# A change to a kernel

A Trainium2 kernel in Tile for eight cores. Each change is traced through the code before it is run; then its result is given, and at the end why.

## The inputs

From the reference program:

~~~python
D_MODEL = 1024
BATCH = 1
SEQ = 256
DEPTH = 1
DEC_BATCH = 1
DEC_SEQ = 512
PAST_LEN = 128
GRID_W = 64
N_MEM = 256
ATT_HEADS = 8
ATT_KV_HEADS = 2
HEAD_DIM = 64
ATT_WIDTH = ATT_HEADS * HEAD_DIM
KV_WIDTH = ATT_KV_HEADS * HEAD_DIM
Q_BLOCK = 128
ROPE_THETA = 10000.0
ROPE_AXIS_DIM = HEAD_DIM // 2
CONV_WIDTH = D_MODEL - ATT_WIDTH
CONV_KSIZE = 31
MIX_WIDTH = ATT_WIDTH + CONV_WIDTH
IN_WIDTH = ATT_WIDTH + 2 * KV_WIDTH + 2 * CONV_WIDTH
MEM_HEADS = 4
MEM_HEAD_DIM = D_MODEL // MEM_HEADS
N_GROUPS = 4
EXPERTS_PER_GROUP = 8
N_EXPERTS = N_GROUPS * EXPERTS_PER_GROUP
TOP_K = 2
D_EXPERT = 256
LN_EPS = 1e-5
RMS_EPS = 1e-6
DEEPNORM_ALPHA = (2.0 * DEPTH) ** 0.25
DEEPNORM_BETA = (8.0 * DEPTH) ** -0.25
kernel_name = 'hybrid_bidir_encoder_gqa_conformer_hmoe'
~~~

The reference program's inputs, by name, type and shape, before any split over the cores:

~~~text
x_prompt: bfloat16 [1, 256, 1024]
x_sample: bfloat16 [1, 512, 1024]
mem_prompt: bfloat16 [1, 256, 1024]
mem_sample: bfloat16 [1, 256, 1024]
ln_in_g: bfloat16 [1024]
ln_in_b: bfloat16 [1024]
ln_mem_g: bfloat16 [1024]
ln_mem_b: bfloat16 [1024]
w_in: bfloat16 [1, 1024, 1792]
q_norm_g: bfloat16 [1, 64]
k_norm_g: bfloat16 [1, 64]
conv_w: bfloat16 [1, 31, 512]
conv_b: bfloat16 [1, 512]
conv_ln_g: bfloat16 [1, 512]
conv_ln_b: bfloat16 [1, 512]
w_mix_out: bfloat16 [1, 1024, 1024]
ln1_g: bfloat16 [1, 1024]
ln1_b: bfloat16 [1, 1024]
w_cq: bfloat16 [1, 1024, 1024]
w_ck: bfloat16 [1, 1024, 1024]
w_cv: bfloat16 [1, 1024, 1024]
w_co: bfloat16 [1, 1024, 1024]
ln2_g: bfloat16 [1, 1024]
ln2_b: bfloat16 [1, 1024]
w_router_g: bfloat16 [1, 1024, 4]
b_router_g: bfloat16 [1, 4]
w_router_e: bfloat16 [1, 4, 1024, 8]
b_router_e: bfloat16 [1, 4, 8]
w_e_gate: bfloat16 [1, 32, 1024, 256]
w_e_up: bfloat16 [1, 32, 1024, 256]
w_e_down: bfloat16 [1, 32, 256, 1024]
ln3_g: bfloat16 [1, 1024]
ln3_b: bfloat16 [1, 1024]
~~~

## The kernel

This version passes the check below. Parts that the changes do not touch are left out, as marked.

~~~python
from concourse.libnrt import PhysicalAddress, get_dma_mask_from_physical, logical_to_physical_core_id
import ml_dtypes
import numpy as np
from concourse import mybir
import concourse.bass as bass
BF = mybir.dt.bfloat16
F = mybir.dt.float32
I32 = mybir.dt.int32
A = mybir.AluOpType
AF = mybir.ActivationFunctionType
X = mybir.AxisListType.X
G8 = [list(range(8))]
ALPHA = 2.0 ** 0.25
NS = 48
MW = 448
W = 158
MESH = ("core_a", "core_b", "hbm")
def input_shard_spec():
    return {
        "w_ck": (None, None, MESH),
        "w_cv": (None, None, MESH),
        "mem_prompt": (None, MESH, None),
        "mem_sample": (None, MESH, None),
    }
def _tables():
    tab = np.zeros((8, 128, 132), np.float32)
    inv = 10000.0 ** (-np.arange(0, 32, 2, dtype=np.float32) / 32)
    for c in range(8):
# ... lines 29 to 31 left out
        ang = np.concatenate([(pos // 64)[:, None] * inv, (pos % 64)[:, None] * inv], -1).astype(np.float32)
        tab[c, :, 0:64] = np.repeat(np.cos(ang), 2, axis=1)
        s = np.repeat(np.sin(ang), 2, axis=1)
        s[:, 0::2] *= -1
        tab[c, :, 64:128] = s
        tab[c, :, 128] = float(c != 0)
        tab[c, :, 129] = float(c != 7)
        tab[c, 0:32, 130] = 1.0
        tab[c, 64:128, 130] = 1.0
    cst = np.zeros((128, 480), np.float32)
    cst[:, 0:128] = np.eye(128)
    cst[:, 128:256] = np.triu(np.ones((128, 128)), 1)
    cst[:, 256:352] = np.arange(96)[None]
    cst[:, 352:480] = 1.0
    return tab, cst.astype(ml_dtypes.bfloat16)
def kernel(tc, ins, outs):
    nc = tc.nc
    V, S, Gp, T = nc.vector, nc.scalar, nc.gpsimd, nc.tensor
    pid = nc.partition_id()
    tab_np, cst_np = _tables()
    tab_d = nc.inline_tensor(tab_np, name="tab")
    cst_d = nc.inline_tensor(cst_np, name="cst")
    xp, xs = ins["x_prompt"][0], ins["x_sample"][0]
    def act(out, in_, func=AF.Identity, **kw):
        return S.activation(out, in_, func, **kw)
    def a2a(dst, src, how, pat):
        with tc.collective(replica_groups=G8, shared_outs=[dst], sems=1) as cc:
            (recv,) = cc.sems
            cc.remote_dma_broadcast_einops(dst, src, remote_sem=recv, **{how: pat})
            cc.wait_inc(recv, 16, acquire=[dst])
    import contextlib
    with contextlib.ExitStack() as es:
# ... lines 64 to 69 left out
        def bank(dt=F, tag=None):
            tag = tag or ("s" if dt is F else "t")
            return pps[tag].tile([128, 512 if dt is F else 1024], dt, tag="b", name="bk")
        def fill(n, src):
            pw = bank(tag="s")
            for _ in range(n):
                T.matmul(pw[:, 0:src.shape[1]], lhsT=wu[:, 0:128], rhs=src, start=True, stop=True)
        tctr = [0]
        def st(shape, dt, name=None):
            tctr[0] += 1
            return cp.tile(shape, dt, name=f"{name or 't'}{tctr[0]}", tag=f"{name or 't'}{tctr[0]}")
        e2_cm = tc.sbuf_pool(name="e2", bufs=1, side="right")
        e2 = e2_cm.__enter__()
        ep_cm = tc.sbuf_pool(name="ep", bufs=1)
        ep = ep_cm.__enter__()
        xa = ep.tile([128, 1024], BF, name="xa")
        xb = ep.tile([96, 1024], BF, name="xb")
        cst = cp.tile([128, 480], BF, name="cst")
        tab = cp.tile([128, 132], F, name="tab")
        vr = cp.tile([72, 128], BF, name="vr")
        cwr = cp.tile([124, 128], BF, name="cwr")
        qg = cp.tile([128, 2, 64], BF, name="qg")
        mh = cp.tile([128, 16], F, name="mh")
        V.memset(xa[32:64, :], 0.0)
        V.memset(xb[64:96, :], 0.0)
        V.memset(mh[:], -0.5)
        row = {}
        r = 0
        vecs = ["ln_in_g", "ln_in_b", "ln_mem_g", "ln_mem_b", "ln1_g", "ln1_b", "ln2_g", "ln2_b",
                "conv_ln_g", "conv_ln_b"]
        for n in vecs:
            row[n] = r
            r += 4 if n.startswith("conv") else 8
        def load_vec(eng, n):
            v = ins[n]
            v = v[0] if len(v.shape) == 2 else v
            k = v.shape[0] // 128
            eng.dma_start(out=vr[row[n]:row[n] + k, :], in_=v.rearrange("(k p) -> k p", p=128))
        wq = ep.tile([128, 8, 768], BF, name="wq")
        wc = ep.tile([128, 8, 1024], BF, name="wc")
        wck = e2.tile([128, 8, 128], BF, name="wck")
        wcv = e2.tile([128, 8, 128], BF, name="wcv")
        wm = wp.tile([128, 8, 1024], BF, name="wm")
        wcq = wp.tile([128, 8, 1024], BF, name="wcq")
        w_in = ins["w_in"][0].rearrange("(k p) n -> p k n", p=128)
        w_mix = ins["w_mix_out"][0]
        Y = nc.sync
        S.dma_start(out=xb[0:32, :], in_=ins["mem_prompt"][0])
        Y.dma_start(out=xa[64:128, :], in_=xs[bass.ds(pid * 64, 64), :])
        S.dma_start(out=xb[32:64, :], in_=ins["mem_sample"][0])
# ... lines 120 to 124 left out
        S.dma_start(out=cst[:], in_=cst_d[:, :])
        load_vec(S, vecs[0])
        load_vec(S, vecs[1])
        S.dma_start(out=cwr[:], in_=ins["conv_w"][0].rearrange("t (c p) -> (t c) p", p=128))
        Y.dma_start(out=tab[:], in_=tab_d[bass.ds(pid, 1)].rearrange("o p c -> (o p) c"))
        cvb = cp.tile([1, 512], BF, name="cvb")
        wr = cp.tile([128, 8, 36], BF, name="wr")
        br = cp.tile([1, 36], BF, name="br")
        g3 = cp.tile([128, 1024], BF, name="g3")
        b3 = cp.tile([128, 1024], BF, name="b3")
# ... lines 135 to 146 left out
        def gate(t, src):
            V.tensor_copy(t, src)
        def gate_p(t, src):
            Gp.tensor_copy(t, src)
        def loads_1():
            for t, n in ((wck, "w_ck"), (wcv, "w_cv")):
                gate(t[:, :, 0:1], kvT[:, 0:8].unsqueeze(2))
                Y.dma_start(out=t[:], in_=ins[n][0].rearrange("(k p) n -> p k n", p=128))
            gate(wm[:, :, 0:1], kvT[:, 0:8].unsqueeze(2))
            for h in range(2):
                Y.dma_start(out=wm[64 * h:64 * h + 64, 0:4, :],
                            in_=w_mix[256 * h:256 * h + 256, :].rearrange("(i d) n -> d i n", d=64))
            for i in range(4, 8, 2):
                Y.dma_start(out=wm[:, i:i + 2, :], in_=w_mix.rearrange("(k p) n -> p k n", p=128)[:, i:i + 2, :])
            gate(wcq[:, :, 0:1], kvT[:, 0:8].unsqueeze(2))
            for i in range(0, 8, 2):
                Y.dma_start(out=wcq[:, i:i + 2, :], in_=ins["w_cq"][0].rearrange("(k p) n -> p k n", p=128)[:, i:i + 2, :])
        def loads_2():
            gate_p(wr[:, :, 0:1], mkv[:, 512:520].unsqueeze(2))
            gate_p(g3[:, 0:1], mkv[:, 512:513])
            gate_p(b3[:, 0:1], mkv[:, 512:513])
            gate_p(br[0:1, 0:36], mkv[0:1, 512:548])
            Y.dma_start(out=wr[:, :, 0:4], in_=ins["w_router_g"][0].rearrange("(k p) g -> p k g", p=128))
            for g in range(4):
                Y.dma_start(out=wr[:, :, 4 + 8 * g:12 + 8 * g], in_=ins["w_router_e"][0, g].rearrange("(k p) e -> p k e", p=128))
            Y.dma_start(out=br[:, 0:4], in_=ins["b_router_g"][0:1, :])
            Y.dma_start(out=br[:, 4:36], in_=ins["b_router_e"].rearrange("o g e -> o (g e)"))
            Y.dma_start(out=g3[:], in_=ins["ln3_g"][:, :].to_broadcast([128, 1024]))
            Y.dma_start(out=b3[:], in_=ins["ln3_b"][:, :].to_broadcast([128, 1024]))
        ident, tri, iota, ones = cst[:, 0:128], cst[:, 128:256], cst[:, 256:352], cst[:, 352:480]
        identf = cp.tile([128, 128], F, name="identf")
        V.tensor_copy(identf[:], ident)
        wu = cp.tile([128, 512], BF, name="wu")
        V.memset(wu[:], 0.0)
        wu2 = cp.tile([128, 512], BF, name="wu2")
        V.memset(wu2[:], 0.0)
        def warm_after(n, src):
            S.copy(wu2[0:src.shape[0], 0:1], src)
            fill(n, wu2[:])
        warm = cp.tile([1, 2], F, name="warm")
        act(warm[:], mh[0:1, 0:2], AF.Tanh)
        vT = cp.tile([128, 32], F, name="vT")
        vT2 = cp.tile([128, 40], F, name="vT2")
        cwT = cp.tile([128, 124], F, name="cwT")
        hcl = cp.tile([128, 8], F, name="hcl")
        dg = e2.tile([128, 124, 128], BF, name="dg")
        def diag_pool(i0, i1):
            Gp.affine_select(out=dg[:, i0:i1, :], in_=cwT[:, i0:i1].unsqueeze(2).broadcast_to([128, i1 - i0, 128]),
                             pattern=[[0, i1 - i0], [-1, 128]], compare_op=A.is_equal, fill=0.0, base=0, channel_multiplier=1)
        def diag_act(i0, i1):
            for i in range(i0, i1):
                S.mul(dg[:, i, :], ident, cwT[:, i:i + 1])
        def late_vecs():
            V.tensor_copy(vT2[:], pv3[:, 32:72])
            V.tensor_scalar(out=hcl[:], in0=vT2[:, 32:40], scalar1=0.5 / ALPHA, scalar2=None, op0=A.mult)
        def vt(n, k):
            c = row[n] + k
            return vT[:, c:c + 1] if c < 32 else vT2[:, c - 32:c - 31]
        def ln_stats(halves, n, eps=1e-5, warm=0):
            p = n
            s6 = st([128, 12], F, "s6")
            for i, hf in enumerate(halves):
                V.bn_stats(out=s6[0:p, 6 * i:6 * i + 6], in_=hf)
                if warm and i == 0:
                    warm_after(warm, s6[0:p, 0:1])
            mv = st([128, 2], F, "mv")
            V.bn_aggr(out=mv[0:p, :], in_=s6[0:p, :])
            ve = st([128, 1], F, "ve")
            V.tensor_scalar(out=ve[0:p, :], in0=mv[0:p, 1:2], scalar1=eps, scalar2=None, op0=A.add)
            rs = st([128, 1], F, "rs")
            Gp.tensor_tensor(out=rs[0:p, :], in0=ve[0:p, :], in1=mh[0:p, 0:1], op=A.pow)
            return mv, rs
        def ln_apply(halves, n, dst, mv, rs):
            p = n
            nm = st([128, 1], F, "nm")
            V.scalar_tensor_tensor(out=nm[0:p, :], in0=mv[0:p, 0:1], scalar=-1.0, in1=rs[0:p, :], op0=A.mult, op1=A.mult)
            act(dst[0:p, 512:1024], halves[1], scale=rs[0:p, :], bias=nm[0:p, :])
            V.tensor_scalar(out=dst[0:p, 0:512], in0=halves[0], scalar1=mv[0:p, 0:1], scalar2=rs[0:p, :],
                            op0=A.subtract, op1=A.mult)
        def ln(halves, n, dst, eps=1e-5, warm=0):
            mv, rs = ln_stats(halves, n, eps, warm)
            if dst is not None:
                ln_apply(halves, n, dst, mv, rs)
            return mv, rs
        def tevac(i, out, in_, gname, bname, k):
            if i % 2:
                act(out, in_, scale=vt(gname, k), bias=vt(bname, k))
            else:
                V.tensor_scalar(out=out, in0=in_, scalar1=vt(gname, k), scalar2=vt(bname, k), op0=A.mult, op1=A.add)
        xha = ep.tile([128, 1024], F, name="xha")
        xhb = ep.tile([96, 1024], F, name="xhb")
        hTh = ep.tile([128, 8, 30], BF, name="hTh")
        hTa = cp.tile([128, 8, 128], BF, name="hTa")
        hT = hTa
        mT = ep.tile([128, 8, 64], BF, name="mT")
        pst = tc.manual_schedule(engines={mybir.EngineType.PE, mybir.EngineType.DVE, mybir.EngineType.Pool, mybir.EngineType.Activation})
        pst.__enter__()
        fill(18, wu[:])
        pv1, pv2 = bank(BF), bank(BF)
        T.transpose(pv1[:, 0:124], cwr[:], ident[0:124, 0:124])
        T.transpose(pv2[:, 0:32], vr[0:32, :], ident[0:32, 0:32])
        fill(10, wu[:])
        xah, xbh = [[t[:, 0:512], t[:, 512:1024]] for t in (xa, xb)]
        mva, rsa = ln_stats(xah, 128)
        ln_apply(xah, 128, xha, mva, rsa)
        mvb, rsb = ln_stats(xbh, 96)
        V.tensor_copy(vT[:], pv2[:, 0:32])
        V.tensor_scalar(out=cwT[:], in0=pv1[:, 0:124], scalar1=0.5, scalar2=None, op0=A.mult)
        diag_pool(0, 10)
        pa = [bank(tag="h"), bank(tag="h")]
        for k in range(8):
            T.transpose(pa[k // 4][:, (k % 4) * 128:(k % 4 + 1) * 128], xha[:, k * 128:(k + 1) * 128], identf[:])
        for k in (0, 4, 1, 5, 2, 6, 3, 7):
            tevac(k // 4, hT[:, k, :], pa[k // 4][:, (k % 4) * 128:(k % 4 + 1) * 128], "ln_in_g", "ln_in_b", k)
        ln_apply(xbh, 96, xhb, mvb, rsb)
        for s0, c2 in ((32, 129), (49, 128)):
            V.tensor_scalar(out=hT[:, :, s0:s0 + 15], in0=hT[:, :, s0:s0 + 15], scalar1=tab[:, c2:c2 + 1], scalar2=None, op0=A.mult)
        diag_act(20, 27)
        tA = cp.tile([128, 2, 64], F, name="tA")
        tB = cp.tile([128, 2, 32, 2], F, name="tB")
        for i in (1, 0):
            Gp.tensor_tensor(out=tA[:, i, :], in0=tab[:, 0:64], in1=qg[:, i, :], op=A.mult)
            for o in range(2):
                Gp.tensor_tensor(out=tB[:, i, :, o], in0=tab[:, 64:128].rearrange("p (i o) -> p i o", o=2)[:, :, o],
                                 in1=qg[:, i, :].rearrange("p (i o) -> p i o", o=2)[:, :, 1 - o], op=A.mult)
        diag_pool(10, 20)
        zq, zk = bank(), bank()
        for k in range(8):
            T.matmul(zk[:, 0:256], lhsT=hT[:, k, :], rhs=wq[:, k, 512:768], start=k == 0, stop=k == 7)
            T.matmul(zq[:], lhsT=hT[:, k, :], rhs=wq[:, k, 0:512], start=k == 0, stop=k == 7)
        pz = [bank(), bank(), bank(tag="h"), bank(tag="h")]
        for c in range(4):
            T.matmul(pz[c][:, 0:2 * W], lhsT=wu[0:1, 0:128], rhs=wu[0:1, 0:2 * W], start=True, stop=False, skip_group_check=True)
        def glu_in(c, k, o, n, src):
            for s in range(2):
                T.matmul(pz[c][:, s * W + o:s * W + o + n], lhsT=wc[:, k, s * 512 + c * 128:s * 512 + (c + 1) * 128], rhs=src,
                         start=False, stop=False, skip_group_check=True)
        def glu_main(k):
            for c in range(4):
                glu_in(c, k, 0, 128, hT[:, k, :])
        def rope(z, nh, ti, out_ap, nm, between=None):
            sq = ep.tile([128, nh, 64], F, name="sq" + nm, tag="rt" + nm)
            act(sq[:], z, AF.Square)
            if nh == 2:
                diag_act(27, 31)
            ss = ep.tile([128, nh], F, name="ss" + nm)
            V.reduce_sum(out=ss[:], in_=sq[:], axis=X)
            V.tensor_scalar(out=ss[:], in0=ss[:], scalar1=1.0 / 64, scalar2=1e-6, op0=A.mult, op1=A.add)
            rs = ep.tile([128, nh], F, name="rs" + nm)
            if between:
                between()
            Gp.tensor_tensor(out=rs[:], in0=ss[:], in1=mh[:, 0:nh], op=A.pow)
            zn = ep.tile([128, nh, 64], F, name="zn" + nm)
            t2 = ep.tile([128, nh, 32, 2], F, name="t2" + nm, tag="rt" + nm)
            for o in range(2):
                V.tensor_tensor(out=t2[:, :, :, o], in0=z.rearrange("p h (i o) -> p h i o", o=2)[:, :, :, 1 - o],
                                in1=tB[:, ti, :, o].unsqueeze(1).broadcast_to([128, nh, 32]), op=A.mult)
            V.tensor_tensor(out=zn[:], in0=z, in1=tA[:, ti, :].unsqueeze(1).broadcast_to([128, nh, 64]), op=A.mult)
            V.tensor_tensor(out=zn[:], in0=zn[:], in1=t2[:].rearrange("p h i o -> p h (i o)"), op=A.add)
            for h0 in range(0, nh, 4):
                n = min(nh, 4)
                dst = out_ap if nh == 2 else out_ap[:, h0 // 4]
                V.tensor_tensor(out=dst, in0=zn[:, h0:h0 + n], in1=rs[:, h0:h0 + n].unsqueeze(2).broadcast_to([128, n, 64]), op=A.mult)
            return sq, rs
        pbh = bank(tag="t")
        for k in range(8):
            T.transpose(pbh[:, k * 32:(k + 1) * 32], xhb[64:96, k * 128:(k + 1) * 128], identf[64:96, 64:96])
        glu_main(0)
        glu_main(1)
        kr = ep.tile([128, 2, 64], BF, name="kr")
        vv = ep.tile([128, 128], BF, name="vv")
        S.copy(vv[:], zk[:, 128:256])
        rope(zk[:, 0:128].rearrange("p (h d) -> p h d", d=64), 2, 1, kr[:], "k")
        hl = ep.tile([128, 8, 30], F, name="hl")
        g0, b0 = row["ln_in_g"], row["ln_in_b"]
        V.tensor_tensor(out=hl[:], in0=pbh[:, 0:256].rearrange("p (k c) -> p k c", c=32)[:, :, 0:30],
                        in1=vT[:, g0:g0 + 8].unsqueeze(2).broadcast_to([128, 8, 30]), op=A.mult)
        V.tensor_tensor(out=hTh[:], in0=hl[:], in1=vT[:, b0:b0 + 8].unsqueeze(2).broadcast_to([128, 8, 30]), op=A.add)
        for o in range(2):
            V.tensor_scalar(out=hTh[:, :, 15 * o:15 * o + 15], in0=hTh[:, :, 15 * o:15 * o + 15], scalar1=tab[:, 128 + o:129 + o],
                            scalar2=None, op0=A.mult)
        pk = bank(BF)
        T.transpose(pk[:, 128:256], vv[:], ident)
        T.transpose(pk[:, 0:128], kr[:].rearrange("p h d -> p (h d)"), ident)
        glu_main(2)
        glu_main(3)
        pbm = bank(tag="t")
        for k in range(8):
            T.transpose(pbm[:, k * 64:(k + 1) * 64], xhb[0:64, k * 128:(k + 1) * 128], identf[0:64, 0:64])
        glu_main(4)
        glu_main(5)
        for k in range(6):
            for c in range(4):
                glu_in(c, k, 128, 30, hTh[:, k, :])
        kvT = ep.tile([128, 256], BF, name="kvT")
        kva = e2.tile([128, 8, 2, 128], BF, name="kva")
        mTa = e2.tile([128, 8, 512], BF, name="mTa")
        kvav = kva[:].rearrange("p r a t -> p r (a t)")
        def mid_rope():
            V.tensor_copy(kvT[:], pk[:, 0:256])
            cc.remote_dma_broadcast_einops(kvav, kvT[:], remote_sem=r1, repeat="R p f -> S p R f")
            for k in range(8):
                tevac(k // 4, mT[:, k, :], pbm[:, k * 64:(k + 1) * 64], "ln_mem_g", "ln_mem_b", k)
            loads_1()
        with tc.collective(replica_groups=G8, shared_outs=[kvav, mTa[:]], sems=2) as cc:
            r1, r2 = cc.sems
            qs = ep.tile([128, 4, 2, 64], BF, name="qs")
            sqq, rsq = rope(zq[:].rearrange("p (h d) -> p h d", d=64), 8, 0, qs[:].rearrange("p i g d -> p g i d"), "q", mid_rope)
            cc.remote_dma_broadcast_einops(mTa[:], mT[:].rearrange("p k t -> p (k t)"), remote_sem=r2, repeat="R p f -> S p R f")
            for i in range(34, 124, 10):
                diag_pool(i, i + 10)
            diag_act(31, 34)
            cc.wait_inc(r1, 16, acquire=[kvav])
            cc.wait_inc(r2, 16, acquire=[mTa[:]])
        uT = e2.tile([128, 4, 286], BF, name="uT")
        for c in range(4):
            for k in (6, 7):
                glu_in(c, k, 0, 128, hT[:, k, :])
                glu_in(c, k, 128, 30, hTh[:, k, :])
            th = ep.tile([128, W], F, name=f"th{c}")
            act(th[:], pz[c][:, W:2 * W], AF.Tanh, scale=0.5)
            V.scalar_tensor_tensor(out=uT[:, c, 15:143], in0=th[:, 0:128], scalar=1.0, in1=pz[c][:, 0:128], op0=A.add, op1=A.mult)
            V.scalar_tensor_tensor(out=uT[:, c, :].rearrange("p (b t) -> p b t", t=143)[:, :, 0:15],
                                   in0=th[:, 128:W].rearrange("p (b t) -> p b t", t=15), scalar=1.0,
                                   in1=pz[c][:, 128:W].rearrange("p (b t) -> p b t", t=15), op0=A.add, op1=A.mult)
        pv3 = bank(BF)
        T.transpose(pv3[:, 0:72], vr[:], ident[0:72, 0:72])
        late_vecs()
        pst.__exit__(None, None, None)
        pst = tc.manual_schedule(engines={mybir.EngineType.PE})
        pst.__enter__()
        pq = bank(BF)
        for i in range(4):
            T.transpose(pq[:, i * 128:(i + 1) * 128], qs[:, i].rearrange("p g d -> p (g d)"), ident)
        qTs = e2.tile([128, 4, 64], BF, name="qTs")
        qTp = e2.tile([128, 4, 32], BF, name="qTp")
        pqv = pq[:, 0:512].rearrange("p (i t) -> p i t", t=128)
        S.copy(qTs[:], pqv[:, :, 64:128])
        V.tensor_copy(qTp[:], pqv[:, :, 0:32])
        ep_cm.__exit__(None, None, None)
        lp = es.enter_context(tc.sbuf_pool(name="lp", bufs=1, reuse_waits="tile"))
        wco = lp.tile([128, 8, 1024], BF, name="wco")
        for i in range(0, 8, 2):
            Y.dma_start(out=wco[:, i:i + 2, :], in_=ins["w_co"][0].rearrange("(k p) n -> p k n", p=128)[:, i:i + 2, :])
        vTs = e2.tile([128, 8, 64], BF, name="vTs")
        vTp = e2.tile([128, 8, 32], BF, name="vTp")
        V.tensor_copy(vTs[:], kva[:, :, 1, 64:128])
        V.tensor_copy(vTp[:], kva[:, :, 1, 0:32])
        vs = e2.tile([128, 6, 128], BF, name="vs")
        def v_rows():
            pvs = bank(BF)
            for j in range(4):
                T.transpose(pvs[:, j * 128:(j + 1) * 128], vTs[:, 2 * j:2 * j + 2, :].rearrange("p r t -> p (r t)"), ident)
            for j in range(2):
                T.transpose(pvs[:, (4 + j) * 128:(5 + j) * 128], vTp[:, 4 * j:4 * j + 4, :].rearrange("p r t -> p (r t)"), ident)
            V.tensor_copy(vs[:].rearrange("p j d -> p (j d)"), pvs[:, 0:768])
        catT = cp.tile([128, 8, 128], BF, name="catT")
# ... lines 404 to 406 left out
        def softmax(ps, n, scale, nm):
            m = st([128, 1], F, "m")
            V.reduce_max(out=m[:], in_=ps, axis=X)
            V.tensor_scalar(out=m[:], in0=m[:], scalar1=-scale, scalar2=None, op0=A.mult)
            sm = st([128, 1], F, "sm")
            P = e2.tile([128, n], BF, name="P" + nm)
            act(P[:], ps, AF.Exp, scale=scale, bias=m[:], accum_out=sm[:])
            V.reciprocal(sm[:], sm[:])
            V.tensor_scalar(out=P[:], in0=P[:], scalar1=sm[:], scalar2=None, op0=A.mult)
            return P
        U = []
# ... lines 418 to 421 left out
        def att_S(u):
            g, pr = U[u]
            sl = slice(64 * g, 64 * g + 64)
            ps = bank()
            if pr < 2:
                n = 512
                T.matmul(ps[:], lhsT=qTs[sl, 2 * pr:2 * pr + 2, :].rearrange("p i t -> p (i t)"), rhs=kva[sl, :, 0, 64:128], start=True, stop=True)
            else:
                n = 256
                T.matmul(ps[:, 0:256], lhsT=qTp[sl].rearrange("p i t -> p (i t)"), rhs=kva[sl, :, 0, 0:32], start=True, stop=True)
            uP[u] = softmax(ps[:, 0:n], n, 0.125, f"{g}{pr}")
        def att_T(u):
            g, pr = U[u]
            nj = 4 if pr < 2 else 2
            pt = bank(BF)
            for j in range(nj):
                T.transpose(pt[:, j * 128:(j + 1) * 128], uP[u][:, j * 128:(j + 1) * 128], ident)
            PT = e2.tile([128, nj * 128], BF, name=f"PT{g}{pr}")
            if pr % 2:
                S.copy(PT[:], pt[:, 0:nj * 128])
            else:
                V.tensor_copy(PT[:], pt[:, 0:nj * 128])
            uPT[u] = PT
        def att_PV(u):
            g, pr = U[u]
            sl = slice(64 * g, 64 * g + 64)
            j0, nj = (0, 4) if pr < 2 else (4, 2)
            dst = patv[sl, 2 * pr:2 * pr + 2, 64:128] if pr < 2 else patv[sl, :, 0:32]
            for j in range(nj):
                T.matmul(dst, lhsT=vs[:, j0 + j, sl], rhs=uPT[u][:, j * 128:(j + 1) * 128], start=j == 0, stop=j == nj - 1)
        mkv = e2.tile([128, 1024], BF, name="mkv")
        mvT = e2.tile([128, 512], BF, name="mvT")
        mv8 = mTa[:].rearrange("p r (k s t) -> p r k s t", k=8, s=2)
        def mem_k():
            pK = bank()
            for s in range(2):
                for k in range(8):
                    T.matmul(pK[:, s * 256:(s + 1) * 256], lhsT=wck[:, k, :], rhs=mv8[:, :, k, s, :], start=k == 0, stop=k == 7)
            V.tensor_copy(mkv[:, 0:512], pK[:])
        pV = []
        def mem_v(s):
            if s == 0:
                pV.append(bank())
            for k in range(8):
                T.matmul(pV[0][:, s * 256:(s + 1) * 256], lhsT=wcv[:, k, :], rhs=mv8[:, :, k, s, :], start=k == 0, stop=k == 7)
            if s:
                S.copy(mvT[:], pV[0][:])
        def mem_vt():
            pV2 = bank(BF)
            for j in range(4):
                T.transpose(pV2[:, j * 128:(j + 1) * 128], mvT[:, j * 128:(j + 1) * 128], ident)
            S.copy(mkv[:, 512:1024], pV2[:, 0:512])
        pc = bank(tag="h")
        def conv(i0, i1):
            if i0 == 0:
                T.matmul(pc[:], lhsT=ones[0:1, :], rhs=cvb[:], start=True, stop=False, skip_group_check=True)
            for i in range(i0, i1):
                t, c = i // 4, i % 4
                T.matmul(pc[:, c * 128:(c + 1) * 128], lhsT=uT[:, c, t:t + 128], rhs=dg[:, i, :],
                         start=False, stop=i == 123, skip_group_check=True)
        cs = cp.tile([128, 12], F, name="cs")
        xcn = e2.tile([128, 512], BF, name="xcn")
        xc = e2.tile([128, 4, 128], F, name="xc")
        thc = e2.tile([128, 4, 128], F, name="thc")
        def conv_norm():
            V.bn_stats(out=cs[:, 0:6], in_=pc[:])
            V.bn_aggr(out=cs[:, 6:8], in_=cs[:, 0:6])
            V.tensor_scalar(out=cs[:, 8:9], in0=cs[:, 7:8], scalar1=1e-5, scalar2=None, op0=A.add)
            Gp.tensor_tensor(out=cs[:, 9:10], in0=cs[:, 8:9], in1=mh[:, 0:1], op=A.pow)
            V.scalar_tensor_tensor(out=cs[:, 10:11], in0=cs[:, 6:7], scalar=-1.0, in1=cs[:, 9:10], op0=A.mult, op1=A.mult)
            act(xcn[:], pc[:], scale=cs[:, 9:10], bias=cs[:, 10:11])
        def conv_act():
            pct = [bank(BF), bank(BF)]
            for c in range(4):
                T.transpose(pct[c % 2][:, c // 2 * 128:(c // 2 + 1) * 128], xcn[:, c * 128:(c + 1) * 128], ident)
            for c in range(4):
                V.tensor_scalar(out=xc[:, c, :], in0=pct[c % 2][:, c // 2 * 128:(c // 2 + 1) * 128], scalar1=hcl[:, c:c + 1],
                                scalar2=hcl[:, 4 + c:5 + c], op0=A.mult, op1=A.add)
                act(thc[:, c, :], xc[:, c, :], AF.Tanh, scale=ALPHA)
                V.scalar_tensor_tensor(out=catT[:, 4 + c, :], in0=thc[:, c, :], scalar=1.0, in1=xc[:, c, :], op0=A.add, op1=A.mult)
        for u in range(3):
            att_S(u)
# ... lines 504 to 523 left out
        V.tensor_scalar(out=catT[:, 0:4, 64:128], in0=patv[:, :, 64:128], scalar1=1 / ALPHA, scalar2=None, op0=A.mult)
        S.mul(catT[:, 0:4, 0:32], patv[:, :, 0:32], 1 / ALPHA)
        mkva = wp.tile([128, 8, 1024], BF, name="mkva")
        a2a(mkva[:], mkv[:], "repeat", "R p f -> S p R f")
        eg = lp.tile([128, 4, 8, 256], BF, name="eg")
        eu = lp.tile([128, 4, 8, 256], BF, name="eu")
        for t in (eg, eu):
            gate_p(t[:, :, 0, 0:1], mkv[:, 512:516].unsqueeze(2))
        loads_2()
        for g in range(4):
            nc.sync.dma_start(out=eg[:, g], in_=ins["w_e_gate"][0, bass.ds(pid + 8 * g, 1)].rearrange("o (k p) n -> p (o k) n", p=128))
            nc.sync.dma_start(out=eu[:, g], in_=ins["w_e_up"][0, bass.ds(pid + 8 * g, 1)].rearrange("o (k p) n -> p (o k) n", p=128))
        def project(lT, w, resT):
            ps = [bank(tag="h"), bank(tag="h")]
            for k0 in (0, 4):
                for n in range(2):
                    for k in range(k0, k0 + 4):
                        T.matmul(ps[n][:], lhsT=lT[:, k, :], rhs=w[:, k, n * 512:(n + 1) * 512], start=k == 0, stop=k == 7,
                                 skip_group_check=True)
                    if k0 == 0:
                        for k in range(4):
                            T.matmul(ps[n][:, k * 128:(k + 1) * 128], lhsT=resT[:, 4 * n + k, :], rhs=ident, start=False, stop=False,
                                     skip_group_check=True)
            return ps
        def norm_T(ps, gname, bname, nm):
            xh = cp.tile([128, 1024], BF, name="xh" + nm)
            ln([ps[0][:], ps[1][:]], 128, xh, eps=1e-5 / ALPHA ** 2, warm=9)
            hTn = cp.tile([128, 8, 128], BF, name="hT" + nm)
            pt = [bank(BF), bank(BF)]
            for k in range(8):
                T.transpose(pt[k % 2][:, k // 2 * 128:(k // 2 + 1) * 128], xh[:, k * 128:(k + 1) * 128], ident)
            for k in range(8):
                tevac(k, hTn[:, k, :], pt[k % 2][:, k // 2 * 128:(k // 2 + 1) * 128], gname, bname, k)
            return xh, hTn, hTn
        e2_cm.__exit__(None, None, None)
        lp2 = es.enter_context(tc.sbuf_pool(name="lp2", bufs=1, reuse_waits="tile"))
        ed = lp2.tile([128, 4, 2, 1024], BF, name="ed")
# ... lines 561 to 564 left out
        qc = cp.tile([128, 8, 128], BF, name="qc")
        for hh in range(2):
            pq = bank()
            for m in range(4):
                mm = hh * 4 + m
                for k in range(8):
                    T.matmul(pq[:, m * 128:(m + 1) * 128], lhsT=wcq[:, k, mm * 128:(mm + 1) * 128], rhs=h1T[:, k, :],
                             start=k == 0, stop=k == 7)
            if hh:
                S.copy(qc[:, 4:8, :].rearrange("p m t -> p (m t)"), pq[:])
            else:
                V.tensor_copy(qc[:, 0:4, :].rearrange("p m t -> p (m t)"), pq[:])
        Kv = mkva[:, :, 0:512].rearrange("p r (s m) -> p r s m", s=2)
        Vv = mkva[:, :, 512:1024].rearrange("p r (s j d) -> p r s j d", s=2, j=2)
        xoT = cp.tile([128, 8, 128], BF, name="xoT")
# ... lines 580 to 583 left out
        for ti in range(3):
# ... lines 585 to 598 left out
            P = cp.tile([128, 256], BF, name=f"Pc{ti}")
            act(P[:], ps[:, 0:256], AF.Exp, scale=1.0 / 16, bias=m[:], accum_out=sm[:])
            V.reciprocal(sm[:], sm[:])
            V.tensor_scalar(out=P[:], in0=P[:], scalar1=sm[:], scalar2=None, op0=A.mult)
            xP.append(P)
        fill(4, wu[:])
        for ti in range(3):
            units, s, t0 = xu[ti]
            P = xP[ti]
            pt = bank(BF)
            for j in range(2):
                T.transpose(pt[:, j * 128:(j + 1) * 128], P[:, j * 128:(j + 1) * 128], ident)
            PT = cp.tile([128, 256], BF, name=f"PTc{ti}")
            V.tensor_copy(PT[:], pt[:, 0:256])
            fill(1, wu[:])
            for h, p0, n in units:
                for dh in range(2):
                    c = 2 * h + dh
                    for j in range(2):
                        T.matmul(pxv[c // 4][:, c % 4, t0:t0 + n], lhsT=Vv[:, c, s, j, :],
                                 rhs=PT[:, j * 128 + p0:j * 128 + p0 + n], start=j == 0, stop=j == 1)
        fill(3, wu[:])
        for i in range(2):
            V.tensor_scalar(out=xoT[:, 4 * i:4 * i + 4, 64:128], in0=pxv[i][:, :, 64:128], scalar1=1 / ALPHA, scalar2=None, op0=A.mult)
# ... lines 623 to 631 left out
        T.matmul(pl[:, 0:36], lhsT=ones[0:1, :], rhs=br[:], start=False, stop=True)
        fill(6, wu[:])
        gm = cp.tile([128, 4], F, name="gm")
        V.reduce_max(out=gm[:, 0:1], in_=pl[:, 0:4], axis=X)
        V.tensor_scalar(out=gm[:, 1:2], in0=gm[:, 0:1], scalar1=-1.0, scalar2=None, op0=A.mult)
        eg4 = cp.tile([128, 4], F, name="eg4")
        act(eg4[:], pl[:, 0:4], AF.Exp, bias=gm[:, 1:2], accum_out=gm[:, 2:3])
        oh = cp.tile([128, 4], F, name="oh")
        V.tensor_scalar(out=oh[:], in0=pl[:, 0:4], scalar1=gm[:, 0:1], scalar2=None, op0=A.is_ge)
        em = cp.tile([128, 4, 8], F, name="em")
        V.tensor_tensor(out=em[:], in0=pl[:, 4:36].rearrange("p (g e) -> p g e", e=8),
                        in1=oh[:].unsqueeze(2).broadcast_to([128, 4, 8]), op=A.mult)
        el = cp.tile([128, 8], F, name="el")
        V.reduce_sum(out=el[:], in_=em[:].rearrange("p g e -> p e g"), axis=X)
        t8 = cp.tile([128, 8], F, name="t8")
        V.max(out=t8[:], in_=el[:])
        nv = cp.tile([128, 4], F, name="nv")
        V.tensor_scalar(out=nv[:, 0:1], in0=t8[:, 0:1], scalar1=-1.0, scalar2=None, op0=A.mult)
        ee = cp.tile([128, 8], F, name="ee")
        act(ee[:], el[:], AF.Exp, bias=nv[:, 0:1])
        M = cp.tile([128, 8], F, name="M")
        V.tensor_scalar(out=M[:], in0=el[:], scalar1=t8[:, 1:2], scalar2=tab[:, 130:131], op0=A.is_ge, op1=A.mult)
        Mb = cp.tile([128, 8], BF, name="Mb")
        V.tensor_copy(Mb[:], M[:])
        pp8 = bank()
        T.matmul(pp8[:, 0:8], lhsT=tri, rhs=Mb[:], start=True, stop=True)
        T.matmul(pp8[:, 8:16], lhsT=ones, rhs=Mb[:], start=True, stop=True)
        fill(3, wu[:])
        pos = cp.tile([128, 8], F, name="pos")
        V.tensor_scalar(out=pos[:], in0=M[:], scalar1=-1000.0, scalar2=1000.0, op0=A.mult, op1=A.add)
        V.tensor_tensor(out=pos[:], in0=pos[:], in1=pp8[:, 0:8], op=A.add)
        sel = [cp.tile([128, 8, NS], BF, name=f"sel{i}") for i in range(2)]
        def mksel(i):
            V.tensor_tensor(out=sel[i][:], in0=iota[:, i * NS:(i + 1) * NS].unsqueeze(1).broadcast_to([128, 8, NS]),
                            in1=pos[:].unsqueeze(2).broadcast_to([128, 8, NS]), op=A.is_equal)
        mksel(0)
        cnt = cp.tile([128, 1], F, name="cnt")
        V.reduce_max(out=cnt[:], in_=pp8[:, 8:16], axis=X)
        gid = cp.tile([128, 4], F, name="gid")
        gidb = cp.tile([128, 128], BF, name="gidb")
        V.tensor_tensor(out=gid[:], in0=oh[:], in1=iota[:, 0:4], op=A.mult)
        gidr = cp.tile([128, 1], F, name="gidr")
        V.reduce_sum(out=gidr[:], in_=gid[:], axis=X)
        V.tensor_scalar(out=gidb[:], in0=ones, scalar1=gidr[:], scalar2=None, op0=A.mult)
        def moe_pass(i, yr, pool, mid=None):
            msg = pool.tile([128, 8, MW], BF, name=f"msg{i}", tag="m_msg")
            selv = sel[i][:].rearrange("p r c -> p (r c)")
            V.memset(msg[:, :, 9 * NS:MW], 0.0)
            V.tensor_copy(msg[:, :, 9 * NS:9 * NS + 1], cnt[:].unsqueeze(1).broadcast_to([128, 8, 1]))
            for k in range(9):
                pg = bank(tag="sh"[k % 2])
# ... lines 683 to 686 left out
                if k < 8:
                    tevac(k, o, pgv, "ln2_g", "ln2_b", k)
                else:
                    V.tensor_copy(o, pgv)
            if i == 0:
                fill(10, msg[:, 0, 0:MW])
                pst.__exit__(None, None, None)
            rm = pool.tile([128, 8, MW], BF, name=f"rm{i}", tag=f"m_rm{i}")
            a2a(rm[:], msg[:], "rearrange", "R p S f -> S p R f")
            rmv = rm[:, :, 0:9 * NS].rearrange("p r (k j c) -> p k j r c", k=9, j=3)
            gd = pool.tile([128, 3, 8, 16], BF, name=f"gd{i}")
            V.tensor_copy(gd[:], rmv[:, 8])
            gdf = gd[:].rearrange("p j r c -> p (j r c)")
            H = pool.tile([128, 4, 2, 384], BF, name=f"H{i}", tag=f"m_H{i}")
            if mid:
                mid(rm, 0)
            for e in range(4):
                if mid and e == 2:
                    mid(rm, 1)
                for f in range(2):
# ... lines 707 to 710 left out
                    th = pool.tile([128, 384], F, name=f"th{i}{e}{f}", tag=f"mth{i}{f}")
                    act(th[:], p1[:, 0:384], AF.Tanh, scale=0.5)
                    V.scalar_tensor_tensor(out=th[:], in0=th[:], scalar=1.0, in1=p1[:, 0:384], op0=A.add, op1=A.mult)
                    um = pool.tile([128, 384], F, name=f"um{i}{e}{f}", tag=f"mum{i}{f}")
                    V.scalar_tensor_tensor(out=um[:], in0=gdf, scalar=float(e), in1=p2[:, 0:384], op0=A.is_equal, op1=A.mult)
                    V.tensor_tensor(out=H[:, e, f, :], in0=th[:], in1=um[:], op=A.mult)
            y = pool.tile([128, 3, 1024], BF, name=f"y{i}", tag=f"m_y{i}")
            with tc.collective(replica_groups=G8, shared_outs=[yr[:, j] for j in range(3)], sems=3) as cc:
                for j in range(3):
                    for n in range(2):
# ... lines 721 to 725 left out
                        if n:
                            S.copy(y[:, j, n * 512:(n + 1) * 512], py[:])
                        else:
                            V.tensor_copy(y[:, j, n * 512:(n + 1) * 512], py[:])
                    cc.remote_dma_broadcast_einops(yr[:, j], y[:, j], remote_sem=cc.sems[j], rearrange="R (S c) f -> S (R c) f")
                if i == 0:
                    fill(3, y[:, 2, 512:1024])
                for j in range(3):
                    cc.wait_inc(cc.sems[j], 16, acquire=[yr[:, j]])
            return rm
        yr = [fp.tile([128, 3, 1024], BF, name=f"yr{i}") for i in range(2)]
        oall = fp.tile([128, 2, 7, 512], BF, name="oall")
        ex = fp.tile([128, 1024], BF, name="ex")
        V.memset(ex[:], 0.0)
        state = {}
        def mid(rm, ph):
            if ph == 0:
                fl = cp.tile([1, 1], F, name="fl")
                fi = cp.tile([1, 1], I32, name="fi")
# ... lines 745 to 747 left out
                wt = cp.tile([128, 8], F, name="wt")
                V.scalar_tensor_tensor(out=wt[:], in0=ee[:], scalar=1.0, in1=M[:], op0=A.mult, op1=A.mult)
                dn = cp.tile([128, 2], F, name="dn")
# ... lines 751 to 755 left out
                swT = [mp.tile([128, 3, 128], BF, name=f"swT{i}") for i in range(2)]
                for i in range(2):
                    sw = mp.tile([128, 3, 8, 16], BF, name=f"sw{i}")
# ... lines 759 to 788 left out
        of = fp.tile([128, 512], F, name="of")
        ob = [fp.tile([128, 512], BF, name=f"ob{n}") for n in range(2)]
# ... lines 791 to 822 left out
~~~

## The check

Each version is built for the chip and then run in the instruction-level simulator with its race detector on. The run must end, and the outputs must be finite and agree with the reference within bounds. A version can fail by a data race, a semaphore race, a deadlock, NaN or inf, wrong values, a read of memory that it has not written, or a refusal by the build. The simulator fills memory that was never written with NaN and refuses most reads of bytes that still belong to an earlier tile. Tile gives a tile its slot at its first write; tiles of one tag take their slots in the order in which the code first writes them, while other ready work may be reordered; a deadlock over slots is found when the kernel is built. The race detector takes semaphore waits and drains, with what follows from them, as order. Queue order serves between TensorE's matmuls and transposes, except in the row-tile case below; on another engine it does not order a compute instruction's write after an earlier compute instruction's read, whatever the distance. It also counts as data races, when nothing orders them, two engines on one PSUM bank and 32-partition quadrant, reads included; two matmuls from different row tiles of one tiling mode into one bank and quadrant; and two Pool instructions in which different Q7 cores both read or both write the same 16 partitions, the cores being counted from each operand's start partition. A wait on an engine's compute instruction covers its earlier compute instructions. Most reads of SBUF or PSUM bytes last written under another tensor's name are refused, padding included.

## Change 1, to the kernel above

~~~diff
--- before.py
+++ after.py
@@ -198,6 +198,7 @@
                 S.mul(dg[:, i, :], ident, cwT[:, i:i + 1])
         def late_vecs():
             V.tensor_copy(vT2[:], pv3[:, 32:72])
+            V.tensor_copy(vT[:, 16:32], pv3[:, 16:32])
             V.tensor_scalar(out=hcl[:], in0=vT2[:, 32:40], scalar1=0.5 / ALPHA, scalar2=None, op0=A.mult)
         def vt(n, k):
             c = row[n] + k
@@ -242,25 +243,23 @@
         pst = tc.manual_schedule(engines={mybir.EngineType.PE, mybir.EngineType.DVE, mybir.EngineType.Pool, mybir.EngineType.Activation})
         pst.__enter__()
         fill(18, wu[:])
-        pv1, pv2 = bank(BF), bank(BF)
-        T.transpose(pv1[:, 0:124], cwr[:], ident[0:124, 0:124])
-        T.transpose(pv2[:, 0:32], vr[0:32, :], ident[0:32, 0:32])
-        fill(10, wu[:])
+        pv2 = bank(BF)
+        T.transpose(pv2[:, 0:16], vr[0:16, :], ident[0:16, 0:16])
         xah, xbh = [[t[:, 0:512], t[:, 512:1024]] for t in (xa, xb)]
         mva, rsa = ln_stats(xah, 128)
         ln_apply(xah, 128, xha, mva, rsa)
+        V.tensor_copy(vT[:, 0:16], pv2[:, 0:16])
         mvb, rsb = ln_stats(xbh, 96)
-        V.tensor_copy(vT[:], pv2[:, 0:32])
-        V.tensor_scalar(out=cwT[:], in0=pv1[:, 0:124], scalar1=0.5, scalar2=None, op0=A.mult)
-        diag_pool(0, 10)
         pa = [bank(tag="h"), bank(tag="h")]
         for k in range(8):
             T.transpose(pa[k // 4][:, (k % 4) * 128:(k % 4 + 1) * 128], xha[:, k * 128:(k + 1) * 128], identf[:])
+        pv1 = bank(BF)
+        T.transpose(pv1[:, 0:124], cwr[:], ident[0:124, 0:124])
+        fill(4, wu[:])
         for k in (0, 4, 1, 5, 2, 6, 3, 7):
             tevac(k // 4, hT[:, k, :], pa[k // 4][:, (k % 4) * 128:(k % 4 + 1) * 128], "ln_in_g", "ln_in_b", k)
+        V.tensor_scalar(out=cwT[:], in0=pv1[:, 0:124], scalar1=0.5, scalar2=None, op0=A.mult)
         ln_apply(xbh, 96, xhb, mvb, rsb)
-        for s0, c2 in ((32, 129), (49, 128)):
-            V.tensor_scalar(out=hT[:, :, s0:s0 + 15], in0=hT[:, :, s0:s0 + 15], scalar1=tab[:, c2:c2 + 1], scalar2=None, op0=A.mult)
         diag_act(20, 27)
         tA = cp.tile([128, 2, 64], F, name="tA")
         tB = cp.tile([128, 2, 32, 2], F, name="tB")
@@ -269,11 +268,14 @@
             for o in range(2):
                 Gp.tensor_tensor(out=tB[:, i, :, o], in0=tab[:, 64:128].rearrange("p (i o) -> p i o", o=2)[:, :, o],
                                  in1=qg[:, i, :].rearrange("p (i o) -> p i o", o=2)[:, :, 1 - o], op=A.mult)
+        diag_pool(0, 10)
         diag_pool(10, 20)
         zq, zk = bank(), bank()
         for k in range(8):
             T.matmul(zk[:, 0:256], lhsT=hT[:, k, :], rhs=wq[:, k, 512:768], start=k == 0, stop=k == 7)
             T.matmul(zq[:], lhsT=hT[:, k, :], rhs=wq[:, k, 0:512], start=k == 0, stop=k == 7)
+        for s0, c2 in ((32, 129), (49, 128)):
+            V.tensor_scalar(out=hT[:, :, s0:s0 + 15], in0=hT[:, :, s0:s0 + 15], scalar1=tab[:, c2:c2 + 1], scalar2=None, op0=A.mult)
         pz = [bank(), bank(), bank(tag="h"), bank(tag="h")]
         for c in range(4):
             T.matmul(pz[c][:, 0:2 * W], lhsT=wu[0:1, 0:128], rhs=wu[0:1, 0:2 * W], start=True, stop=False, skip_group_check=True)
@@ -287,8 +289,8 @@
         def rope(z, nh, ti, out_ap, nm, between=None):
             sq = ep.tile([128, nh, 64], F, name="sq" + nm, tag="rt" + nm)
             act(sq[:], z, AF.Square)
-            if nh == 2:
-                diag_act(27, 31)
+            if nh == 8:
+                diag_act(27, 34)
             ss = ep.tile([128, nh], F, name="ss" + nm)
             V.reduce_sum(out=ss[:], in_=sq[:], axis=X)
             V.tensor_scalar(out=ss[:], in0=ss[:], scalar1=1.0 / 64, scalar2=1e-6, op0=A.mult, op1=A.add)
@@ -317,22 +319,11 @@
         vv = ep.tile([128, 128], BF, name="vv")
         S.copy(vv[:], zk[:, 128:256])
         rope(zk[:, 0:128].rearrange("p (h d) -> p h d", d=64), 2, 1, kr[:], "k")
-        hl = ep.tile([128, 8, 30], F, name="hl")
-        g0, b0 = row["ln_in_g"], row["ln_in_b"]
-        V.tensor_tensor(out=hl[:], in0=pbh[:, 0:256].rearrange("p (k c) -> p k c", c=32)[:, :, 0:30],
-                        in1=vT[:, g0:g0 + 8].unsqueeze(2).broadcast_to([128, 8, 30]), op=A.mult)
-        V.tensor_tensor(out=hTh[:], in0=hl[:], in1=vT[:, b0:b0 + 8].unsqueeze(2).broadcast_to([128, 8, 30]), op=A.add)
-        for o in range(2):
-            V.tensor_scalar(out=hTh[:, :, 15 * o:15 * o + 15], in0=hTh[:, :, 15 * o:15 * o + 15], scalar1=tab[:, 128 + o:129 + o],
-                            scalar2=None, op0=A.mult)
         pk = bank(BF)
         T.transpose(pk[:, 128:256], vv[:], ident)
         T.transpose(pk[:, 0:128], kr[:].rearrange("p h d -> p (h d)"), ident)
         glu_main(2)
         glu_main(3)
-        pbm = bank(tag="t")
-        for k in range(8):
-            T.transpose(pbm[:, k * 64:(k + 1) * 64], xhb[0:64, k * 128:(k + 1) * 128], identf[0:64, 0:64])
         glu_main(4)
         glu_main(5)
         for k in range(6):
@@ -345,44 +336,56 @@
         def mid_rope():
             V.tensor_copy(kvT[:], pk[:, 0:256])
             cc.remote_dma_broadcast_einops(kvav, kvT[:], remote_sem=r1, repeat="R p f -> S p R f")
-            for k in range(8):
-                tevac(k // 4, mT[:, k, :], pbm[:, k * 64:(k + 1) * 64], "ln_mem_g", "ln_mem_b", k)
-            loads_1()
+            hl = ep.tile([128, 8, 30], F, name="hl")
+            g0, b0 = row["ln_in_g"], row["ln_in_b"]
+            V.tensor_tensor(out=hl[:], in0=pbh[:, 0:256].rearrange("p (k c) -> p k c", c=32)[:, :, 0:30],
+                            in1=vT[:, g0:g0 + 8].unsqueeze(2).broadcast_to([128, 8, 30]), op=A.mult)
+            V.tensor_tensor(out=hTh[:], in0=hl[:], in1=vT[:, b0:b0 + 8].unsqueeze(2).broadcast_to([128, 8, 30]), op=A.add)
+            for o in range(2):
+                V.tensor_scalar(out=hTh[:, :, 15 * o:15 * o + 15], in0=hTh[:, :, 15 * o:15 * o + 15], scalar1=tab[:, 128 + o:129 + o],
+                                scalar2=None, op0=A.mult)
         with tc.collective(replica_groups=G8, shared_outs=[kvav, mTa[:]], sems=2) as cc:
             r1, r2 = cc.sems
             qs = ep.tile([128, 4, 2, 64], BF, name="qs")
             sqq, rsq = rope(zq[:].rearrange("p (h d) -> p h d", d=64), 8, 0, qs[:].rearrange("p i g d -> p g i d"), "q", mid_rope)
+            loads_1()
+            for i in range(34, 64, 10):
+                diag_pool(i, i + 10)
+            uT = e2.tile([128, 4, 286], BF, name="uT")
+            for c in range(4):
+                for k in (6, 7):
+                    glu_in(c, k, 0, 128, hT[:, k, :])
+                    glu_in(c, k, 128, 30, hTh[:, k, :])
+                th = ep.tile([128, W], F, name=f"th{c}")
+                act(th[:], pz[c][:, W:2 * W], AF.Tanh, scale=0.5)
+                V.scalar_tensor_tensor(out=uT[:, c, 15:143], in0=th[:, 0:128], scalar=1.0, in1=pz[c][:, 0:128], op0=A.add, op1=A.mult)
+                V.scalar_tensor_tensor(out=uT[:, c, :].rearrange("p (b t) -> p b t", t=143)[:, :, 0:15],
+                                       in0=th[:, 128:W].rearrange("p (b t) -> p b t", t=15), scalar=1.0,
+                                       in1=pz[c][:, 128:W].rearrange("p (b t) -> p b t", t=15), op0=A.add, op1=A.mult)
+            pv3 = bank(BF)
+            T.transpose(pv3[:, 0:72], vr[:], ident[0:72, 0:72])
+            late_vecs()
+            pq = bank(BF)
+            for i in range(4):
+                T.transpose(pq[:, i * 128:(i + 1) * 128], qs[:, i].rearrange("p g d -> p (g d)"), ident)
+            qTs = e2.tile([128, 4, 64], BF, name="qTs")
+            qTp = e2.tile([128, 4, 32], BF, name="qTp")
+            pqv = pq[:, 0:512].rearrange("p (i t) -> p i t", t=128)
+            S.copy(qTs[:], pqv[:, :, 64:128])
+            V.tensor_copy(qTp[:], pqv[:, :, 0:32])
+            pbm = bank(tag="t")
+            for k in range(8):
+                T.transpose(pbm[:, k * 64:(k + 1) * 64], xhb[0:64, k * 128:(k + 1) * 128], identf[0:64, 0:64])
+            for k in range(8):
+                act(mT[:, k, :], pbm[:, k * 64:(k + 1) * 64], scale=vt("ln_mem_g", k), bias=vt("ln_mem_b", k))
             cc.remote_dma_broadcast_einops(mTa[:], mT[:].rearrange("p k t -> p (k t)"), remote_sem=r2, repeat="R p f -> S p R f")
-            for i in range(34, 124, 10):
+            for i in range(64, 124, 10):
                 diag_pool(i, i + 10)
-            diag_act(31, 34)
             cc.wait_inc(r1, 16, acquire=[kvav])
             cc.wait_inc(r2, 16, acquire=[mTa[:]])
-        uT = e2.tile([128, 4, 286], BF, name="uT")
-        for c in range(4):
-            for k in (6, 7):
-                glu_in(c, k, 0, 128, hT[:, k, :])
-                glu_in(c, k, 128, 30, hTh[:, k, :])
-            th = ep.tile([128, W], F, name=f"th{c}")
-            act(th[:], pz[c][:, W:2 * W], AF.Tanh, scale=0.5)
-            V.scalar_tensor_tensor(out=uT[:, c, 15:143], in0=th[:, 0:128], scalar=1.0, in1=pz[c][:, 0:128], op0=A.add, op1=A.mult)
-            V.scalar_tensor_tensor(out=uT[:, c, :].rearrange("p (b t) -> p b t", t=143)[:, :, 0:15],
-                                   in0=th[:, 128:W].rearrange("p (b t) -> p b t", t=15), scalar=1.0,
-                                   in1=pz[c][:, 128:W].rearrange("p (b t) -> p b t", t=15), op0=A.add, op1=A.mult)
-        pv3 = bank(BF)
-        T.transpose(pv3[:, 0:72], vr[:], ident[0:72, 0:72])
-        late_vecs()
         pst.__exit__(None, None, None)
         pst = tc.manual_schedule(engines={mybir.EngineType.PE})
         pst.__enter__()
-        pq = bank(BF)
-        for i in range(4):
-            T.transpose(pq[:, i * 128:(i + 1) * 128], qs[:, i].rearrange("p g d -> p (g d)"), ident)
-        qTs = e2.tile([128, 4, 64], BF, name="qTs")
-        qTp = e2.tile([128, 4, 32], BF, name="qTp")
-        pqv = pq[:, 0:512].rearrange("p (i t) -> p i t", t=128)
-        S.copy(qTs[:], pqv[:, :, 64:128])
-        V.tensor_copy(qTp[:], pqv[:, :, 0:32])
         ep_cm.__exit__(None, None, None)
         lp = es.enter_context(tc.sbuf_pool(name="lp", bufs=1, reuse_waits="tile"))
         wco = lp.tile([128, 8, 1024], BF, name="wco")
~~~

### Trace

1. The diff, hunk by hunk.
 - `late_vecs`: adds a VectorE copy `pv3[:, 16:32]` to `vT[:, 16:32]`.
 - Start of the manual schedule: the first transpose shrinks to `vr[0:16, :]`. `pv1`, its transpose and the `cwT` scale move later, `fill(10)` becomes `fill(4)`, `diag_pool(0, 10)` moves, and the two edge masks on `hT` are removed here.
 - After the `tB` loop: `diag_pool(0, 10)` is placed there, and the masks on `hT` follow the `zk`/`zq` matmuls.
 - `rope`: `diag_act(27, 31)` at nh == 2 becomes `diag_act(27, 34)` at nh == 8.
 - After `rope` for k: `hl`/`hTh` are removed, and so are `pbm` and its eight transposes.
 - `mid_rope`: loses the `mT` evacuation and `loads_1()`, and gains `hl` and `hTh`.
 - Collective body: gains `loads_1`, the end of the GLU, `pv3`, `late_vecs`, `pq`, `qTs`/`qTp`, `pbm` and `mT`. The Pool diagonals are split at 64. Semaphores r1 and r2 stay.

2. `vT`. `row` gives ln_in_g 0, ln_in_b 8, ln_mem_g 16, ln_mem_b 24.
 - `V.tensor_copy(vT[:, 0:16], pv2[:, 0:16])` covers k = 0 (columns 0 and 8), k = 4 (4 and 12) and k = 7 (7 and 15), which are the `tevac` uses on `hT`.
 - Could a reader reach columns 16 to 31 before `late_vecs`? The only printed early user, the `mT` evacuation, reads columns 16+k and 24+k and now stands after `late_vecs()` in the collective.
 - The source `pv3[:, 0:72]` is transposed from all of `vr` before that. Sixteen bf16 columns are an even count, so the paired 2-byte transpose write is whole. The question closes at `late_vecs()`.

3. The masks on `hT`. Columns 32:47 and 49:64 are now scaled after the `zk`/`zq` matmuls, so q, k and v of those tokens are unmasked.
 - Who uses them? `kva[sl, :, 0, 64:128]`, `kva[sl, :, 0, 0:32]`, `vTs` (64:128), `vTp` (0:32), `pqv[:, :, 64:128]` and `pqv[:, :, 0:32]` all skip 32 to 63.
 - The GLU reads come after the masks in the code. The mask is a write after TensorE's reads, a dependency that Tile tracks on the tile's access history. No wrong value here.

4. Diagonals. Pool fills 0–10 and 10–20, ScalarE 20–27, ScalarE 27–34 in `rope` for q, and Pool 34–64 by starts 34, 44, 54, then 64–124 by starts 64 to 114. The cover of 0 to 123 is complete, with no overlap. `cwT` is written by its `tensor_scalar` before `diag_act(20, 27)` and both Pool calls.

5. PSUM tag "t". First writes run `pv2`, `pv1`, `pbh`, `pk`, `pv3`, `pq`, `pbm`. The buffer count is in left-out lines 64 to 69; two is assumed as the least generous reading.
 - `pv2` is read by the `vT` copy and `pv1` by `cwT`, both earlier in the code than `pbh` and `pk`.
 - `pv3` needs `pbh` or `pk` free; both are read in `mid_rope`, by `hl` and by the `kvT` copy.
 - `pq` takes the other slot. `pbm` needs `pv3`, whose readers are in `late_vecs`, before it.
 - No slot cycle is found here in the order of the text.

6. PSUM tags "s" and "h". `pa` takes the two h banks, freed by the eight `tevac` calls before `pz[2]` and `pz[3]`. The fills hold an s bank with no reader. `zk`, `zq`, `pz[0]` and `pz[1]` are as before. Nothing new is live here.

7. `hTh`. Before the change, its writers stood straight after `rope` for k:
 `V.tensor_tensor(out=hTh[:], in0=hl[:], in1=vT[:, b0:b0 + 8]...)` and the two edge masks. They now stand in the body of `mid_rope`.
 - When does that body run? `mid_rope` is passed as `between` to the `rope` call for q, inside `with tc.collective(...)`, and runs at `between()`.
 - Which readers come earlier in the text? The hunk around `glu_main(5)` keeps as context `for k in range(6):`. The six old lines 339 to 344 between that hunk and the next are unchanged: `for c in range(4):`, `glu_in(c, k, 128, 30, hTh[:, k, :])`, and the definitions of `kvT`, `kva`, `mTa` and `kvav`. The counts agree, six old lines and six new ones (330 to 335).
 - So those reads are issued by Python before `mid_rope` is even defined.

8. The trips by hand.
 - k = 0, c = 0: `glu_in(0, 0, 128, 30, hTh[:, 0, :])` issues two matmuls, s = 0 to `pz[0][:, 128:158]` and s = 1 to `pz[0][:, 286:316]`, each with moving operand `hTh[:, 0, 0:30]`.
 - k = 3, c = 2 reads `hTh[:, 3, :]` into `pz[2]`. The last trip, k = 5, c = 3, reads `hTh[:, 5, :]` into `pz[3]`. In all, 48 matmuls read `hTh`.
 - Is there any earlier write? `hTh = ep.tile([128, 8, 30], BF, name="hTh")` only names the tile. The printed lines from there to the loop are contiguous and hold no memset, DMA or copy into `hTh`, and the removed block was the only writer.

9. Could the later writes be ordered before the reads?
 - Tile draws dependencies from the order in which instructions are traced, so a write traced after a read becomes a write that waits for the read, not a producer for it.
 - TensorE is under `tc.manual_schedule`, so its order is that of the text, and the 48 matmuls precede everything in the collective.
 - No order puts the data there in time. The tile also has no slot at that point, since a slot comes with the first write.

10. What does such a read meet? The bytes of `hTh` are unwritten, under that name, on every schedule. Either the tooling refuses the read of a tile with no write, or the simulator finds unwritten NaN bytes. A stall is conceivable if the builder waited for a slot that only the later write can give, but the printed lines do not show that.

11. Remaining places.
 - `glu_in` for k = 6 and 7 comes after `mid_rope`, so those reads of `hTh` are good.
 - `uT` and `th` keep their writers. `loads_1` gates on `kvT`, written in `mid_rope`, before it.
 - `mT` is sent after its eight ScalarE activations, and `xhb` is written before the `pbm` transposes. r1 and r2 each keep one send and one `wait_inc` of 16.
 - `qs` is written by `rope` before the `pq` transposes. These close.

12. Weighing. Steps 2 to 6 and 11 close without a fault. Steps 7 to 9 give a fault that is certain and early: the halo half of the GLU reads `hTh` for k = 0 to 5 before its only writers. It comes ahead of any NaN in an output. The forecast is a failure as a read of memory that was never written, with a stall in the build as a less likely face of the same fault.

Verdict before the run: it reads memory that it has not written, or goes out of bounds (chance of passing: 3 in 100).

### Result

The version read memory that it had not written, or went out of bounds.

~~~text
concourse.bass_interp.WorkerFailure: Worker process crashed during simulation: 1 (exit code 1), 2 (exit code 1), 3 (exit code 1), 4 (exit code 1), 5 (exit code 1), 6 (exit code 1), 7 (exit code 1), 8 (exit code 1)
Worker 1 raised RuntimeError: Attempt to read data for sbuf tensor hTh_191 (id: 36) accessed memory that's uninitialized
(The other workers' errors are in this exception's `raised`, and on stderr.)
~~~

## Trying a fix

Steps 7 to 9 found this fault. The message's `hTh_191` (id 36) is the tile of step 7, and the 48 matmuls of step 8 are its early readers. Worker 1's text is printed; workers 1 to 8 exit alike. The readers must follow `mid_rope`.

~~~diff
--- before.py
+++ after.py
@@ -327,7 +327,4 @@
         glu_main(4)
         glu_main(5)
-        for k in range(6):
-            for c in range(4):
-                glu_in(c, k, 128, 30, hTh[:, k, :])
         kvT = ep.tile([128, 256], BF, name="kvT")
         kva = e2.tile([128, 8, 2, 128], BF, name="kva")
@@ -352,4 +349,7 @@
             for i in range(34, 64, 10):
                 diag_pool(i, i + 10)
+            for k in range(6):
+                for c in range(4):
+                    glu_in(c, k, 128, 30, hTh[:, k, :])
             uT = e2.tile([128, 4, 286], BF, name="uT")
             for c in range(4):
~~~

The 48 halo matmuls now follow the `rope` call for q, hence both the `hTh` write and its masks in `mid_rope`. They still precede the tanh reads of each `pz[c]`, and every sum keeps its terms. No tile or bank is added. The remaining risk is a second fault hidden by the early crash, in the moved collective body or in bank counts on left-out lines; the printed order shows none. Chance of passing: 85 in 100.

The patched version passed the check.

The run confirms that the refused read of `hTh` is gone and that no second fault lay behind it in the check; the patched version was not run on a chip. The patch cures the fault and keeps the change's place for the `hTh` writers. It gives up the place of the 48 halo matmuls on TensorE ahead of `with tc.collective(...)`. By the order of the code the loop could also stand in `mid_rope`, after the masks; that was not run.

## Why change 1 failed

The deciding rule, that memory may not be read before it is written, comes from the check. Tile does not supply the missing producer: a write traced after a read can only wait for that read. In the first kernel the `hl`/`hTh` block, printed straight after `rope` for k, protected the loop.

By the code a chip would be harmed too: the weights `wc` would be multiplied with leftover bytes and the products accumulated into the halo columns of `pz`. That was not run.

The trace in hindsight. The forecast was right, and steps 7 to 9 decided it. The recount holds: six unchanged lines between the hunks, 6 × 4 × 2 = 48 matmuls, columns 128:158 and 286:316 of `pz[0]`.

Step 10 left open a refusal, NaN bytes or a stall in the build; the message settles it as a refused read during simulation, so the build found no slot deadlock. Step 5 rested on an assumed two buffers for tag "t", and step 6 likewise took two banks for tag "h", since the pool lines are left out. Steps 2 to 6 and 11 named no second fault, and the patched version, which keeps the lines they trace, passed.

To carry over. When a tile's writers are moved later, for instance into a callback, find where they now run (for a callback, the call that runs it) and check every reader left in the text between the old place and that one, unchanged lines in and between the hunks included.
